# A change to a kernel

A Trainium2 kernel in Tile. Each change is traced through the code before it is run; then its result is given, and at the end why.

## The inputs

From the reference program:

~~~python
D_MODEL = 1024
BATCH = 1
SEQ = 512
DEPTH = 2
N_META = 16
MIX_WIDTH = D_MODEL
FOX_WIDTH = MIX_WIDTH // 2
RET_WIDTH = MIX_WIDTH - FOX_WIDTH
FOX_HEAD_DIM = 64
FOX_HEADS = FOX_WIDTH // FOX_HEAD_DIM
RET_HEADS = 4
RET_HEAD_DIM = RET_WIDTH // RET_HEADS
D_FF = -(-8 * D_MODEL // (3 * 256)) * 256
BLOCK_Q = 128
RET_CHUNK = 128
ROPE_BASE = 10000.0
EPS = 1e-6
FGATE_BIAS_MEAN = 3.0
RET_LOG_GAMMA = tuple(math.log(1.0 - 2.0 ** (-5 - h)) for h in range(RET_HEADS))
IN_SIZES = (FOX_WIDTH, FOX_WIDTH, FOX_WIDTH, FOX_HEADS, RET_WIDTH, RET_WIDTH, RET_WIDTH, RET_WIDTH)
IN_COLS = sum(IN_SIZES)
SPLIT_POINTS = tuple(int(v) for v in np.cumsum(IN_SIZES)[:-1])
kernel_name = "hymba_fox_retnet_hybrid"
_drawn_inputs = setup_inputs
def setup_inputs(seed: int = 0) -> dict:
    key = jax.random.key(seed)
    ks = jax.random.split(key, 12)
    f32 = jnp.float32
    x = jax.random.normal(ks[0], (BATCH, SEQ, D_MODEL), f32)
    meta_tokens = jax.random.normal(ks[1], (N_META, D_MODEL), f32)
    attn_norm = 1.0 + 0.02 * jax.random.normal(ks[2], (DEPTH, D_MODEL), f32)
    w_in = jax.random.normal(ks[3], (DEPTH, D_MODEL, IN_COLS), f32) * D_MODEL ** -0.5
    b_fgate = FGATE_BIAS_MEAN + 0.5 * jax.random.normal(ks[4], (DEPTH, FOX_HEADS), f32)
    ret_gn = 1.0 + 0.02 * jax.random.normal(ks[5], (DEPTH, RET_WIDTH), f32)
    w_out = jax.random.normal(ks[6], (DEPTH, MIX_WIDTH, D_MODEL), f32) * MIX_WIDTH ** -0.5
    ffn_norm = 1.0 + 0.02 * jax.random.normal(ks[7], (DEPTH, D_MODEL), f32)
    w_gate = jax.random.normal(ks[8], (DEPTH, D_MODEL, D_FF), f32) * D_MODEL ** -0.5
    w_up = jax.random.normal(ks[9], (DEPTH, D_MODEL, D_FF), f32) * D_MODEL ** -0.5
    w_down = jax.random.normal(ks[10], (DEPTH, D_FF, D_MODEL), f32) * D_FF ** -0.5
    final_norm = 1.0 + 0.02 * jax.random.normal(ks[11], (D_MODEL,), f32)
    return {"x": x, "meta_tokens": meta_tokens, "attn_norm": attn_norm, "w_in": w_in,
            "b_fgate": b_fgate, "ret_gn": ret_gn, "w_out": w_out, "ffn_norm": ffn_norm,
            "w_gate": w_gate, "w_up": w_up, "w_down": w_down, "final_norm": final_norm}
def setup_inputs(seed=0):
    import zlib
    import numpy as np
    out = dict(_drawn_inputs(seed))
    spreads = {}
    factors = {'ret_gn': 4.224, 'ffn_norm': 2.727, 'final_norm': 2.824}
    for name, (base, spread) in spreads.items():
        noise = np.random.default_rng([zlib.crc32(name.encode()), seed]).standard_normal(out[name].shape)
        drawn = base * np.exp(spread * noise) if base else spread * noise
        out[name] = __import__('jax').numpy.asarray(drawn.astype(out[name].dtype))
    for name, factor in factors.items():
        out[name] = (out[name] * factor).astype(out[name].dtype)
    return out
~~~

## The kernel

This version passes the check below. Parts that the changes do not touch are left out, as marked.

~~~python
import math
from contextlib import ExitStack
import numpy as np
import concourse.bass as bass
import concourse.tile as tile
from concourse import mybir
from concourse._compat import with_exitstack
F32 = mybir.dt.float32
F32R = mybir.dt.float32r
AF = mybir.ActivationFunctionType
ALU = mybir.AluOpType
D = 1024
NK = D // 128
SEQ = 512
META = 16
T = SEQ + META
DEPTH = 2
FH = 8
FP = FH // 2
RH = 4
DFF = 2816
NF = DFF // 128
ROUNDS = ((0, 2), (2, 6), (6, 10), (10, 14), (14, 18), (18, 22))
PLAIN = 2
SEVENTHS = (1, 2, 3, 4)
SEVEN = (0, 1, 2, 3)
HB = NK // 2
EPS = 1e-6
NBLK = SEQ // 128
TP = 128 * (NBLK + 1)
GAMMA = tuple(1.0 - 2.0 ** (-5 - h) for h in range(RH))
# ... lines 32 to 37 stand in the diff
    const = ctx.enter_context(tc.tile_pool(name="const", bufs=1))
# ... lines 39 to 46 stand in the diff
    pick = const.tile([32 + FH, FH], F32, name="pick")
    vec = const.tile([128, vecs.shape[1]], F32, name="vec")
# ... lines 49 to 52 left out
    wide = tmp.tile([128, T], F32R, name="wide", tag="sg", bufs=1)[:, 0:512]
    nc.vector.memset(wide.bitcast(F32), 1.0)
    epsc = const.tile([128, 1], F32, name="epsc")
    nc.vector.memset(epsc, EPS)
    onec = const.tile([128, 1], F32, name="onec")
# ... lines 58 to 64 stand in the diff
            old, cm = phase.pop(side)
            cm.__exit__(None, None, None)
            phase.pop(old)
        if name:
            cm = tc.tile_pool(name=name, bufs=1, side=side, reuse_waits="tile")
            phase[side] = name, cm
            phase[name] = cm.__enter__()
    def enter_att(l):
# ... lines 73 to 111 left out
    def sv(t, real, p0=0, p1=128):
        if real:
            return t[p0:p1, META:T]
        return t[p0:p1, 0:T].rearrange("p (a b) -> p a b", a=2)
    def pv(ps, real, p0=0, p1=128):
        if real:
            return ps[p0:p1, 0, 0:SEQ]
        return ps[p0:p1, :, 0:HALF]
# ... lines 120 to 125 left out
    def split(hi, lo, src, pinned=False):
        return [pin(f, pinned).ins for f in (nc.scalar.copy(hi, src), nc.vector.tensor_sub(lo, src, hi.bitcast(F32)))]
    jobs = []
    later = set()
    def fetch(j):
        job = jobs[j]
        if "load" in job:
            job["load"]()
        elif "raw" not in job:
            n = job["src"].shape[1]
            job["raw"] = wp.tile([128, NK, 128], F32, name="raw", tag="raw", bufs=4)
# ... lines 137 to 145 stand in the diff
        job = jobs[j]
        fetch(j)
# ... lines 148 to 161 stand in the diff
            c0 = job["split"]
            c1 = min(n, c0 + (2 if j < 2 and c0 < 4 else 4))
            size, hi, lo = job["w"][c0 // job["w"][0][0]]
            o = c0 % size
            hi, lo = hi[:, o:o + c1 - c0], lo[:, o:o + c1 - c0]
            marks, after, before = job["after"] or (None, None, None)
# ... lines 168 to 174 left out
    def dense_steps(src, parts, pool=False, banks=False, ahead=(1, 4), own=None, wait=None, far=False, after=None):
        j = len(jobs)
        jobs.append({"src": src, "pool": pool, "own": own, "after": after})
        def chunk(k0, k, n, xs, cols, ps, done):
            def go():
# ... lines 180 to 184 left out
                size = jobs[j]["w"][0][0]
                _, hi, lo = jobs[j]["w"][(k0 + k) // size]
# ... lines 187 to 192 left out
                if k == n - 1:
                    done(ps[0]) if wait is None else wait.append((ps[0], done))
                for half, at_step in enumerate(ahead):
                    if k0 + k == at_step:
# ... lines 197 to 202 stand in the diff
            ps = []
            steps += [chunk(k0, k, n, xs, cols, ps, done) for k in range(n)]
        return steps
    def run(steps):
        for f in steps:
            f()
    def late(f):
        later.add(f)
        return f
    def spread(steps, a, b):
        d = (b - a) / max(len(steps) - 1, 1)
        return [(a + (i + (0.8 if f in later else 0)) * d, f) for i, f in enumerate(steps)]
    def merge(base, *placed):
        todo = sorted((p for group in placed for p in group), key=lambda p: p[0])
        out = []
        for i, f in enumerate(base):
            while todo and todo[0][0] <= i:
# ... lines 220 to 229 stand in the diff
    def tt(name, dt=F32):
        tag, bufs = tags[name]
        return tmp.tile([128, T], dt, name=name, tag=tag, bufs=bufs)
    def at(tag, dt=F32R, shape=(128, T), bufs=None):
        return phase["att"].tile(list(shape), dt, name=tag, tag=tag, bufs=bufs)
    def fft(tag, dt=F32R, shape=(128, T), bufs=None):
        return phase["ffn"].tile(list(shape), dt, name=tag, tag=tag, bufs=bufs)
    def col_parts(src, cols, pinned=False):
# ... lines 238 to 247 left out
    def col_rstd(parts, n, cols, rname, pinned=False, aside=False, mark=None):
# ... lines 249 to 272 left out
    FULL = ((0, HALF), (HALF, T))
    REAL = ((META, T),)
# ... lines 275 to 278 left out
    def scale_split(st, gcol, cols, then=None):
# ... lines 280 to 293 left out
    def squares(st, cols, pinned=False, att=True):
# ... lines 295 to 313 left out
    def rstd(st, cols, rname="R", pinned=False):
# ... lines 315 to 317 left out
    V_ATTN, V_FFN, V_FIN, V_GN = 0, 2 * NK, 4 * NK, 5 * NK
    ROWS = ((0, 64), (64, 128))
# ... lines 320 to 322 left out
    def gate_weights(l, st, pinned=False):
# ... lines 324 to 344 left out
        for ps, (c0, c1) in zip(psf, FULL):
# ... lines 346 to 377 left out
    def fox_dense(l, g, ly, real, st):
        QC = REAL if real else FULL
        first = l + g == 0
# ... lines 381 to 426 left out
        return [dense_steps(w_in[l, 3 * g + i], [(0, lambda k: ly["x"][k], NK, c, f)], g > 0 or (i == 2 and not first), i == 2,
                            ((), (6, 6))[i] if first and i < 2 else (1, 4), own if first and i == 2 else None, ly["wait"] if first and i < 2 else None)
# ... lines 429 to 451 left out
            pt = take(pm_tiles, "pm") if b < 0 else p_tiles[0][:, PSTEP * b:PSTEP * b + nk]
# ... lines 453 to 532 left out
                    nc.tensor.transpose(rb[:, 128 * b:128 * b + 128], st["rows"][:, 128 * b:128 * b + 128], idt)
# ... lines 534 to 537 left out
        steps = []
# ... lines 539 to 553 left out
    KOFF = (0, 128, 256, 384, SEQ)
    KLEN = (128, 128, 128, 128, META)
    def ret_dense(l, hd, ly, real, st, which, other):
        QC = REAL if real else FULL
        def rope_done(nm, rl):
            def go(ps):
                xsw = tt("xsw")
                nc.scalar.copy(sv(xsw, rl, 0, 64), pv(ps, rl, 64, 128))
                nc.scalar.copy(sv(xsw, rl, 64, 128), pv(ps, rl, 0, 64))
                nc.vector.tensor_mul(sv(xsw, rl), sv(xsw, rl), sv(ly["sr"], rl))
                t1 = tt("tq")
                nc.vector.tensor_mul(sv(t1, rl), pv(ps, rl), sv(ly["cr"], rl))
                nc.vector.tensor_add(sv(t1, rl), sv(t1, rl), sv(xsw, rl))
                th = at(nm + "h")
                tl = at(nm + "l")
                split(sv(th, rl), sv(tl, rl), sv(t1, rl))
                st[nm] = (th, tl)
# ... lines 571 to 592 left out
        job = {"q": (0, QC, rope_done("rq", real)), "k": (1, FULL, rope_done("rk", False)),
               "v": (2, FULL, v_done), "g": (3, QC, g_done)}
# ... lines 595 to 597 left out
        QC = REAL if real else FULL
        qlo = META if real else 0
        kept = {}
# ... lines 601 to 692 left out
                            st["rest"] = nc.vector.tensor_sub(sv(sl, real), sv(sq, real), sv(sh, real).bitcast(F32)).ins
# ... lines 694 to 719 left out
    def add_h(m, real, after=None):
        def go(ps):
            if isinstance(ps, list):
                for t, (c0, c1) in zip(ps, REAL if real else FULL):
                    nc.vector.tensor_add(h[m][:, c0:c1], t[:, 0:c1 - c0], h[m][:, c0:c1])
            else:
                with tc.high_priority():
                    add = nc.vector.tensor_add(sv(h[m], real), pv(ps, real), sv(h[m], real))
                if after is not None:
                    after["added", m] = add.ins
        return go
    def out_proj(l, rnd, mix, real, after=None):
        cols = REAL if real else FULL
        xs = lambda k: mix[k]["mix"]
# ... lines 734 to 736 left out
        return sum([dense_steps(w_out[l, rnd, m2], [(4 * s, xs, 4, cols, add_h(2 * m2 + s, real, after[0] if after else None)) for s in range(2)],
                                rnd == 0 or m2 < 3, rnd == 1 and m2 == 1, () if rnd == 1 and m2 == 3 else (1, 4),
                                spent(m2) if rnd == 1 and 0 < m2 < 3 else None, far=rnd == 1 and m2 == 1, after=after[m2] if after and m2 else None) for m2 in range(NK // 2)], [])
    def ffn(l, st, real, last):
        QC = REAL if real else FULL
        t0 = META if real else 0
        w = (T - t0) // 2
        HC = ((t0, t0 + w), (t0 + w, T))
# ... lines 745 to 751 stand in the diff
        def act_tile(f):
            return fft(f"ah{f % 8}"), fft(f"al{f % 8}")
        def g_done(f):
            def go(ps):
                sg = tt("sg")
                if isinstance(ps, list):
                    for v, (c0, c1) in zip(ps, QC):
                        nc.vector.scalar_tensor_tensor(sg[:, c0:c1], v[:, 0:c1 - c0], RSC, st["R"][:, c0:c1],
                                                       ALU.mult, ALU.mult)
                else:
                    nc.vector.scalar_tensor_tensor(sv(sg, real), pv(ps, real), RSC, sv(st["R"], real), ALU.mult, ALU.mult)
                silu(sv(sg, real))
                sgs[f] = sg
            return go
        def u_done(f):
            def go(ps):
                u = tt("tq")
                with tc.high_priority() if f == PLAIN - 1 else ExitStack():
                    nc.vector.scalar_tensor_tensor(sv(u, real), pv(ps, real), RSC, sv(st["R"], real), ALU.mult, ALU.mult)
                nc.vector.tensor_mul(sv(u, real), sv(u, real), sv(sgs[f], real))
                fh, fl = act_tile(f)
                split(sv(fh, real), sv(fl, real), sv(u, real))
                acts[f] = (fh, fl)
            return go
        def x_forms(k):
# ... lines 777 to 791 left out
            return go
        def t_form(i):
            return lambda k: [t[:, k % 2, i] for t in st["t"][k // 2]]
# ... lines 795 to 817 stand in the diff
                        nc.tensor.matmul(bank()[:, 0:b.shape[-1]], a[:, o + k, :], b, start=(fresh and k == 0 and i == 0),
# ... lines 819 to 824 stand in the diff
            return [i for i in SEVENTHS if ROUNDS[i][0] <= f < ROUNDS[i][1]]
        def token_forms(f, u2):
            r = seventh(f)[0]
            f0 = ROUNDS[r][0]
            k = (f - f0) % 2
            first = [two(t)[:, 1] for t in acts[f0 + k]]
# ... lines 831 to 849 left out
        def fourth_form(r, k):
            if k == 0:
                forms[r] = [tt("sqh", F32R), tt("sql", F32R)]
            c, d = (halves[k][:, i] for i in range(2))
            hi, lo = forms[r, 4, k] = [two(t)[:, k] for t in forms[r]]
            nc.vector.tensor_sub(c, c, d)
            split(hi, lo, c)
        def form(r, n):
            return lambda k: forms[r, n, k]
# ... lines 859 to 934 stand in the diff
                if "a" not in self.t:
# ... lines 936 to 944 stand in the diff
                with tc.high_priority() if self.f == PLAIN else ExitStack():
# ... lines 946 to 956 stand in the diff
                splits(hi, lo, a[:, HB:NK])
# ... lines 958 to 967 stand in the diff
            def keep(self, i):
                def go():
                    z, y, x = (self.bank(n)()[:, 0:w] for n in "zyx")
                    with tc.high_priority():
                        if i == 0:
                            nc.scalar.copy(z, x)
                        elif i == 1:
                            self.t["e"] = fft("e", F32, (128, 272), 2)[:, 0:w]
                            nc.scalar.copy(self.t["e"], y)
                        elif i == 2:
                            nc.vector.tensor_add(y, x, self.t["e"])
                        else:
                            nc.vector.tensor_add(self.t["e"], x, self.t["e"])
                return go
# ... lines 982 to 985 left out
                    nc.vector.scalar_tensor_tensor(two(sg), self.t["zy"][:, :, 0:w], RSC, two(st["R"]), ALU.mult, ALU.mult)
# ... lines 987 to 989 left out
            def done(self):
# ... lines 991 to 1000 left out
                if self.f - ROUNDS[seventh(self.f)[0]][0] < 2:
                    split(two(fh)[:, 0], two(fl)[:, 0], u2[:, 0])
                else:
                    split(fh[:, c], fl[:, c], u[:, c])
# ... lines 1005 to 1020 stand in the diff
                if t:
                    return
# ... lines 1023 to 1072 stand in the diff
            units[f + 1] = Unit(f + 1)
            heads[f + 1] = units[f + 1].head()
            return heads[f + 1][0]
        steps = []
        fills = []
        for r, (f0, f1) in enumerate(ROUNDS):
            for f in range(f0, f1):
# ... lines 1080 to 1087 stand in the diff
                    heads = {i: u.head() for i, u in units.items()}
                    steps += [s for i in range(2) for t in heads.values() for s in t[i]]
# ... lines 1090 to 1127 stand in the diff
            na, nb = PA[1] - PA[0], PB[1] - PB[0]
            fin = {}
            adds = []
            def add_part(m, c0, c1, bank):
                def go():
                    adds.append((m, bank()))
                    if c0 == t0 and m == 0:
                        return
                    for i, ps in adds:
                        f = nc.vector.tensor_add(h[i][:, c0:c1], ps[:, 0:c1 - c0], h[i][:, c0:c1])
                        if c0 > t0:
                            pin(f)
                    adds.clear()
                return go
            rnd = []
            for c0, c1 in (PA, PB):
                for m in range(NK):
                    ps = []
                    def bank(ps=ps, m=m, c0=c0):
                        if not ps:
                            if c0 == t0 and m < 2:
                                if "pair" not in fin:
                                    fin["pair"] = psum()
                                ps.append(fin["pair"][:, m])
# ... lines 1152 to 1158 stand in the diff
                nc.scalar.activation(fin["ya"][m // HB][:, m % HB], h[m][:, ca], AF.Copy, scale=gf[:, m:m + 1])
            def scale_b(*ms):
# ... lines 1161 to 1253 left out
            places = [(end, after_a)] + [(end + n * (i + 1), f) for i, f in enumerate(
                (after_0, after_1, after_2, after_3, after_4, after_5, after_6, after_7))]
            steps += merge(rnd, places)
        for i in range(HB):
            steps.insert(NK + 4 + 7 * i, x_forms(i))
# ... lines 1259 to 1265 stand in the diff
        real = l == DEPTH - 1
        QC = REAL if real else FULL
        ly, ff = {"wait": []}, {}
        fox = [{} for _ in range(FP)]
        ret = [{} for _ in range(RH)]
# ... lines 1271 to 1283 left out
        plan = []
# ... lines 1285 to 1311 left out
        def more_ring(i):
            return lambda: convert(ff["first"][i])
# ... lines 1314 to 1322 left out
        def aside():
            for i, (ps, done) in enumerate(ly["wait"]):
                t = tt("tq")
                pin(nc.scalar.copy(sv(t, False), pv(ps, False)))
                ly["wait"][i] = t, done
            convert(4, NK, True)
        def scaled():
# ... lines 1330 to 1336 stand in the diff
            plan += [lambda: squares(ly, FULL)] + q[:7] + stats + q[7:] + gates + sums + k
        plan += v + [ropes]
        def ret_places(hd, *places):
            f = rs[hd]
            return list(zip(places, (f[0], f[1], f[2], f[4], f[3], f[5], f[6], f[7], f[8], f[9])))
        for g in range(2):
            main, rest = fs[g]
# ... lines 1344 to 1347 left out
        main, rest = fs[2]
# ... lines 1349 to 1351 left out
        main, rest = fs[3]
# ... lines 1353 to 1357 left out
        plan += merge(base, spread(main, 2, 46.5), spread(rest, 51, 56),
                      ret_places(2, 26, 23.5, 24.5, 32, 28, 33.5, 36, 56.5, 40.5, 57.5),
                      ret_places(3, 52, 45.5, 47.5, 57.5, 54.9, 58.5, 60, 64.1, 63, 64.2))
# ... lines 1361 to 1373 stand in the diff
    cos, sin = np.cos(ang), np.sin(ang)
    rope = np.stack([np.concatenate([cos, cos], 0), np.concatenate([-sin, sin], 0)]).astype(np.float32)
# ... lines 1376 to 1383 left out
def kernel(x, meta_tokens, attn_norm, w_in, b_fgate, ret_gn, w_out, ffn_norm, w_gate, w_up, w_down, final_norm):
# ... lines 1385 to 1391 left out
    cols = []
# ... lines 1393 to 1398 left out
    cols = np.concatenate(cols)
# ... lines 1400 to 1405 left out
    order = [0, 4, 1, 5, 2, 6, 3, 7]
# ... lines 1407 to 1412 left out
        "w_gate": tiles(a["w_gate"]),
        "w_up": tiles(a["w_up"]),
# ... lines 1415 to 1424 left out
    for n, v in ins.items():
        v = np.ascontiguousarray(v)
        arrays[n] = v
        args.append(nc.dram_tensor(n, v.shape, mybir.dt.from_np(v.dtype), kind="ExternalInput").ap())
    args.append(nc.dram_tensor("out_t", (NK, 128, SEQ), F32, kind="ExternalOutput").ap())
# ... lines 1430 to 1434 left out
~~~

## The check

Each version is built for the chip and then run in the instruction-level simulator with its race detector on. The run must end, and the outputs must be finite and agree with the reference within bounds. A version can fail by a data race, a semaphore race, a deadlock, NaN or inf, wrong values, a read of memory that it has not written, or a refusal by the build. The simulator fills memory that was never written with NaN and refuses most reads of bytes that still belong to an earlier tile. Tile gives a tile its slot at its first write; tiles of one tag take their slots in the order in which the code first writes them, while other ready work may be reordered; a deadlock over slots is found when the kernel is built.

## Change 1, to the kernel above

~~~diff
--- before.py
+++ after.py
@@ -32,6 +32,8 @@
 NEG = -1.0e30
 HALF = T // 2
 PSTEP = 416
+UP = 0
+LEAD = 14
 @with_exitstack
 def hybrid_kernel(ctx, tc, x_t, w_in, w_fl, w_out, w_gate, w_up, w_down, vecs, b_fg, rope, decay, mask, ident, out_t):
     nc = tc.nc
@@ -39,8 +41,6 @@
     state = ctx.enter_context(tc.tile_pool(name="state", bufs=1))
     wp = ctx.enter_context(tc.tile_pool(name="wp", bufs=2))
     tmp = ctx.enter_context(tc.tile_pool(name="tmp", bufs=2))
-    psd = ctx.enter_context(tc.tile_pool(name="psd", bufs=2, space=bass.MemoryType.PSUM))
-    psa = ctx.enter_context(tc.tile_pool(name="psa", bufs=4, space=bass.MemoryType.PSUM))
     h = [state.tile([128, T], F32, name=f"h{k}") for k in range(NK)]
     idt = const.tile([128, 128], F32, name="idt")
     msk = const.tile([128, T], F32, name="msk")
@@ -58,7 +58,7 @@
     nc.vector.memset(onec, 1.0)
     nc.gpsimd.memset(msk[:, 0:T - 128], 0.0)
     p_tiles, t_tiles, pm_tiles, v_tiles, end_tiles, q_tiles, k_tiles, f_tiles = [], [], [], [], [], [], [], []
-    rot = {"pm": 0}
+    rot = {"pm": 0, "": 0}
     phase = {}
     def enter(name, side="left"):
         if side in phase:
@@ -137,9 +137,12 @@
             if j > 1:
                 nc.sync.dma_start(job["raw"], job["src"]) if n == NK else \
                     nc.sync.dma_start(job["raw"][:, 0:n], job["src"])
-    def wring(tag):
-        pool = phase["ring"] if tag[0] == "f" else wp
-        return pool.tile([128, NK, 128], F32R, name=tag, tag=tag, bufs=3 if tag[0] == "f" else 2)
+    def slot(i):
+        pool, n, size = (phase["ring"], f"f{i - 2}", HB) if i > 1 else (wp, f"{i}", NK)
+        return [pool.tile([128, size, 128], F32R, name=p + n, tag=p + n, bufs=1) for p in ("whi", "wlo")]
+    def wring():
+        rot[""] += 1
+        return slot((rot[""] - 1) % 2)
     def convert(j, upto=NK, pinned=False):
         if j >= len(jobs):
             return
@@ -148,14 +151,14 @@
         if "make" in job:
             if "w" not in job:
                 n = job["n"]
-                hi, lo = (wring(job["ring"] + p) for p in ("whi", "wlo"))
+                hi, lo = slot(job["slot"])
                 job["w"] = [(NK, hi, lo)]
                 job["make"](hi[:, 0:n], lo[:, 0:n])
             return
         n = job["src"].shape[1]
         if "w" not in job:
             job["w"] = job["own"]() if job["own"] else \
-                [(NK, *[wring(i) for i in ("whi", "wlo")])]
+                [(NK, *wring())]
             job["split"] = 0
         sub = nc.gpsimd.tensor_sub if job["pool"] else nc.vector.tensor_sub
         while job["split"] < min(n, upto):
@@ -197,6 +200,7 @@
                         convert(j + 1, 4 * half + 4)
                         if far:
                             convert(j + 2, 4 * half + 4)
+            go.use = j, 2
             return go
         steps = []
         for k0, xs, n, cols, done in parts:
@@ -220,10 +224,27 @@
                 out.append(todo.pop(0)[1])
             out.append(f)
         return out + [f for _, f in todo]
-    def psum():
-        return psd.tile([128, 2, 512], F32, name="psd", tag="psd")
-    def psum_a():
-        return psa.tile([128, 512], F32, name="psa", tag="psa")
+    def banks(ffn):
+        for cm in reversed(phase.pop("banks", [])):
+            cm.__exit__(None, None, None)
+        if ffn is None:
+            return
+        phase["banks"] = cms = [tc.tile_pool(name=n, bufs=k, space=bass.MemoryType.PSUM, reuse_waits="tile") for n, k in (("psd", 2), ("psa", 4))]
+        for n, cm in zip(("psd", "psa"), cms):
+            phase[n] = cm.__enter__()
+        rot.update(psd=0, psa=0, ffn=ffn)
+    def bank_tile(key, n, i, shape):
+        tag, bufs = key, n
+        if rot["ffn"]:
+            if i is None:
+                rot[key] += 1
+                i = rot[key] - 1
+            tag, bufs = f"{key}{i % n}", 1
+        return phase[key].tile([128, *shape], F32, name=tag, tag=tag, bufs=bufs)
+    def psum(i=None):
+        return bank_tile("psd", 2, i, (2, 512))
+    def psum_a(i=None):
+        return bank_tile("psa", 4, i, (512,))
     tags = {"tq": ("w", 4), "xsw": ("w", 4), "sq": ("w", 4), "sd": ("w", 4), "ol": ("w", 4), "z": ("w", 4),
             "z2": ("w", 4), "sqh": ("sqh", 1), "sql": ("sql", 1), "ge": ("nwt", 1), "r": ("w", 4),
             "sg": ("sg", 1), "R": ("R", 1), "nwt": ("nwt", 1), "ss": ("nwt", 1)}
@@ -745,7 +766,6 @@
         xs = lambda k: st["x"][k]
         sgs, acts = {}, {}
         held = []
-        turns = [len(jobs)]
         halves, forms = {}, {}
         def two(t):
             return t[:, t0:T].rearrange("p (a b) -> p a b", a=2)
@@ -795,23 +815,46 @@
         def x_block(row, col):
             c0, c1 = HC[col]
             return lambda k: [t[:, c0:c1] for t in st["x"][HB * row + k]]
-        def add_job(ring=None, **job):
-            job["ring"] = "f" if ring == "f" or ring is None and turns[0] % 2 else ""
-            turns[0] += ring is None
+        def add_job(**job):
             jobs.append(job)
             return len(jobs) - 1
-        def need(j):
-            for i in range(j, min(j + jobs[j].get("reach", 3), len(jobs))):
-                if i <= j or "make" in jobs[i]:
-                    convert(i)
+        def place_jobs(steps):
+            clock, first, final = [0], {}, {}
+            for n, s in enumerate(steps):
+                j, cost = getattr(s, "use", (None, 0))
+                clock.append(clock[-1] + cost)
+                first.setdefault(j, n)
+                final[j] = n
+            first.pop(None)
+            free = dict.fromkeys(range(5), -1)
+            begin = {}
+            order = sorted(first, key=first.get)
+            whole = [j for j in order if jobs[j].get("n") == NK]
+            for i, j in enumerate(order):
+                if "make" not in jobs[j]:
+                    for s in ((2, 3), (UP,), (), (1 - UP,))[i]:
+                        free[s] = final[j]
+                    continue
+                some = (UP,) if j in whole else [s for s in free if s != UP or first[j] > final[whole[-1]]]
+                s = jobs[j]["slot"] = min(some, key=free.get)
+                n = first[j]
+                while n > free[s] + 1 and clock[n] > clock[first[j]] - LEAD:
+                    n -= 1
+                begin.setdefault(n, []).append(j)
+                free[s] = final[j]
+            def both(js, s):
+                def go():
+                    for j in js:
+                        convert(j)
+                    s()
+                return go
+            return [both(begin[n], s) if n in begin else s for n, s in enumerate(steps)]
         def splits(hi, lo, src):
             nc.scalar.copy(hi, src)
             nc.vector.tensor_sub(lo, src, hi.bitcast(F32))
         def product(j, o, x, bank, fresh, final, n=HB, done=None):
             def chunk(k):
                 def go():
-                    if k == 0:
-                        need(j)
                     _, hi, lo = jobs[j]["w"][0]
                     xh, xl = x(k)
                     for i, (a, b) in enumerate(((hi, xh), (hi, xl), (lo, xh))):
@@ -819,6 +862,7 @@
                                          stop=(k == n - 1 and i == 2), skip_group_check=not (fresh and final))
                     if k == n - 1 and done:
                         done()
+                go.use = j, 1
                 return go
             return [chunk(k) for k in range(n)]
         def seventh(f):
@@ -859,76 +903,84 @@
         def act_block(f0, row, col):
             return lambda k: [two(t)[:, col] for t in acts[f0 + 2 * row + k]]
         class Pair:
-            def __init__(self, r, p):
-                self.r, self.p = r, p
+            def __init__(self, r, p, other):
+                self.r, self.p, self.other = r, p, other
                 self.f0, self.f1 = ROUNDS[r]
                 self.t = {}
-                self.w1 = add_job("f", load=self.load, make=self.make1, n=NK)
-            def rest(self):
-                self.w2 = add_job(load=self.load, make=self.make2, n=6)
+                self.j = [add_job(load=self.load, make=m, n=n) for m, n in ((self.make1, 4), (self.make2, 4), (self.make3, 4), (self.make4, 2))]
             def load(self):
                 if "r" not in self.t:
                     t = self.t["r"] = wp.tile([128, NK, 128], F32, name="raw", tag="raw", bufs=4)
                     for i in range(2):
                         nc.sync.dma_start(t[:, HB * i:HB * i + HB], w_down[l, 2 * self.p + i, :, self.f0:self.f1])
             def make1(self, hi, lo):
+                splits(hi, lo, self.t["r"][:, 0:4])
+            def make2(self, hi, lo):
                 r = self.t["r"]
                 s = self.t["s"] = fft("S", F32, (128, HB, 128), 2)
-                splits(hi[:, 0:4], lo[:, 0:4], r[:, 0:4])
                 nc.vector.tensor_add(s[:, 2:4], r[:, 4:6], r[:, 6:8])
                 nc.vector.tensor_sub(s[:, 0:2], s[:, 2:4], r[:, 0:2])
-                splits(hi[:, 4:8], lo[:, 4:8], s)
-            def make2(self, hi, lo):
+                splits(hi, lo, s)
+            def make3(self, hi, lo):
+                r = self.t["r"]
+                nc.vector.tensor_sub(r[:, 4:6], r[:, 0:2], r[:, 4:6])
+                splits(hi, lo, r[:, 4:8])
+            def make4(self, hi, lo):
                 r, s = self.t["r"], self.t["s"]
-                nc.vector.tensor_sub(r[:, 4:6], r[:, 0:2], r[:, 4:6])
-                splits(hi[:, 0:4], lo[:, 0:4], r[:, 4:8])
                 nc.vector.tensor_sub(r[:, 2:4], r[:, 2:4], s[:, 0:2])
-                splits(hi[:, 4:6], lo[:, 4:6], r[:, 2:4])
+                splits(hi, lo, r[:, 2:4])
+            def home(self, n):
+                if n in (1, 6, 5):
+                    return shared()[:, self.p, (1, 6, 5).index(n)]
+                i, col = {2: (0, 0), 3: (0, 1), 4: (1, 0), 7: (1, 1)}[n]
+                return two(h[2 * self.p + i])[:, col]
             def bank(self, n):
                 def go():
                     if n not in self.t:
-                        if n == "x":
-                            self.t["x"] = psum_a()
+                        if n in (6, 5):
+                            ps = self.t["both"] = psum(self.other())
+                            self.t[6], self.t[5] = ps[:, 0], ps[:, 1]
                         else:
-                            ps = self.t["zy"] = psum()
-                            self.t["z"], self.t["y"] = ps[:, 0], ps[:, 1]
+                            self.t[n] = psum_a(spare(n in (2, 4)))
                     return self.t[n]
                 return go
-            def keep(self):
-                z, x = (self.bank(n)()[:, 0:w] for n in "zx")
-                with tc.high_priority():
-                    nc.scalar.copy(z, x)
-            def add(self, i, col, n):
+            def move(self, n, back):
                 def go():
-                    o = two(h[2 * self.p + i])
+                    self.bank(n)()
+                    if n in (6, 5):
+                        o, v = shared()[:, self.p, 1:3], self.t["both"][:, :, 0:w]
+                    else:
+                        o, v = self.home(n), self.t[n][:, 0:w]
                     with tc.high_priority():
-                        if col is None:
-                            nc.vector.tensor_add(o, self.t["zy"][:, :, 0:w], o)
-                        else:
-                            nc.vector.tensor_add(o[:, col], self.t[n][:, 0:w], o[:, col])
+                        nc.scalar.copy(o, v) if back else nc.scalar.copy(v, o)
                 return go
             def steps(self):
-                x, y, z = (self.bank(n) for n in "xyz")
-                r, b = self.r, lambda row, col: act_block(self.f0, row, col)
-                return (product(self.w1, 0, b(0, 0), x, True, False, 2, self.keep),
-                        product(self.w1, 4, form(r, 2), x, False, False, 2, self.add(0, 1, "x")),
-                        product(self.w1, 2, b(1, 0), z, False, True, 2),
-                        product(self.w1, 6, form(r, 1), y, True, False, 2, self.add(1, 1, "y")),
-                        product(self.w2, 0, form(r, 3), x, False, False, 2, self.add(1, 1, "x")),
-                        product(self.w2, 4, b(1, 1), y, False, True, 2, self.add(0, None, "zy")),
-                        product(self.w2, 2, form(r, 4), x, False, True, 2, self.add(1, 0, "x")))
+                b = lambda row, col: act_block(self.f0, row, col)
+                first = self.r == SEVENTHS[0]
+                x = {1: (0, 0, b(0, 0)), 2: (0, 2, b(1, 0)), 6: (1, 0, form(self.r, 2)), 5: (1, 2, form(self.r, 1)),
+                     7: (2, 0, form(self.r, 3)), 4: (2, 2, form(self.r, 4)), 3: (3, 0, b(1, 1))}
+                fresh = lambda n: first and n in (1, 6, 5)
+                return ({n: product(self.j[j], o, t, self.bank(n), fresh(n), True, 2, None if n == 6 else self.move(n, True)) for n, (j, o, t) in x.items()},
+                        {n: [] if fresh(n) else [self.move(n, False)] for n in x})
+            def join(self):
+                g = {n: self.home(n) for n in range(1, 8)}
+                for o, x, y in ((2, 2, 1), (1, 1, 6), (5, 1, 5), (3, 3, 5), (1, 1, 7), (4, 4, 1), (7, 7, 5)):
+                    nc.vector.tensor_add(g[o], g[x], g[y])
+        def shared():
+            if "shared" not in st:
+                st["shared"] = fft("pp", F32, (128, NK // 2, 3, w))
+            return st["shared"]
+        def spare(i):
+            return st["order"][2 + i]
         class Unit:
             def __init__(self, f):
                 self.f = f
                 self.t = {}
-                self.w1 = add_job(load=self.load, make=self.make1, n=NK)
+                self.w1 = [add_job(load=self.load, make=self.make1(i), n=HB) for i in range(2)]
             def second(self):
                 self.w2 = add_job(load=self.load, make=self.make2, n=NK)
             def third(self):
-                self.w3 = add_job(load=self.load, make=self.make3, n=NK)
-            def rest(self):
-                self.second()
-                self.third()
+                self.w3 = [add_job(load=self.load, make=self.make3(i), n=HB) for i in range(2)]
             def last(self):
                 self.w4 = add_job(load=self.load, make=self.make4, n=HB)
             def load(self):
@@ -936,9 +988,11 @@
                     for n, src, pool, tag, bufs in (("a", w_gate, wp, "raw", 4), ("b", w_up, phase["ffn"], "fraw", 2)):
                         self.t[n] = pool.tile([128, NK, 128], F32, name=tag, tag=tag, bufs=bufs)
                         nc.sync.dma_start(self.t[n], src[l, self.f])
-            def make1(self, hi, lo):
-                with tc.issue_after(st["ready"]) if self.f == PLAIN else ExitStack():
-                    splits(hi, lo, self.t["a"])
+            def make1(self, i):
+                def go(hi, lo):
+                    with tc.issue_after(st["ready"]) if self.f == PLAIN else ExitStack():
+                        splits(hi, lo, self.t["a"][:, HB * i:HB * i + HB])
+                return go
             def make2(self, hi, lo):
                 a, b = self.t["a"], self.t["b"]
                 s = self.t["s"] = fft("S", F32, (128, NK, 128), 2)
@@ -946,11 +1000,14 @@
                     nc.vector.tensor_add(s[:, HB:NK], b[:, 0:HB], b[:, HB:NK])
                     nc.vector.tensor_sub(s[:, 0:HB], s[:, HB:NK], a[:, 0:HB])
                     splits(hi, lo, s)
-            def make3(self, hi, lo):
-                a, b = self.t["a"], self.t["b"]
-                with tc.high_priority(60) if self.f == PLAIN else ExitStack():
-                    nc.vector.tensor_sub(b[:, 0:HB], a[:, 0:HB], b[:, 0:HB])
-                    splits(hi, lo, b)
+            def make3(self, i):
+                def go(hi, lo):
+                    a, b = (self.t[n][:, HB * i:HB * i + HB] for n in "ab")
+                    with tc.high_priority(60) if self.f == PLAIN else ExitStack():
+                        if i == 0:
+                            nc.vector.tensor_sub(b, a, b)
+                        splits(hi, lo, b)
+                return go
             def make4(self, hi, lo):
                 a, s = self.t["a"], self.t["s"]
                 nc.vector.tensor_sub(a[:, HB:NK], a[:, HB:NK], s[:, 0:HB])
@@ -958,10 +1015,12 @@
             def bank(self, n):
                 def go():
                     if n not in self.t:
+                        if "order" not in st:
+                            st["order"], st["zy"] = [rot["psa"] + i for i in range(4)], rot["psd"]
                         if n == "x":
-                            self.t["x"] = psum_a()
+                            self.t["x"] = psum_a(st["order"][self.f % 2])
                         else:
-                            ps = self.t["zy"] = psum()
+                            ps = self.t["zy"] = psum(st["zy"] + self.f)
                             self.t["z"], self.t["y"] = ps[:, 0], ps[:, 1]
                     return self.t[n]
                 return go
@@ -1005,16 +1064,16 @@
                 token_forms(self.f, u2)
             def head(self):
                 x, z = (self.bank(n) for n in "xz")
-                return (product(self.w1, 0, x_block(0, 0), x, True, False, done=self.keep(0)),
-                        product(self.w1, HB, x_block(1, 0), z, False, True))
+                return (product(self.w1[0], 0, x_block(0, 0), x, True, False, done=self.keep(0)),
+                        product(self.w1[1], 0, x_block(1, 0), z, False, True))
             def rows(self):
                 x, y = (self.bank(n) for n in "xy")
                 return (product(self.w2, HB, t_form(0), y, True, False, done=self.keep(1)),
                         product(self.w2, 0, t_form(2), x, False, False),
-                        product(self.w3, 0, t_form(1), x, False, False, done=self.keep(3)),
+                        product(self.w3[0], 0, t_form(1), x, False, False, done=self.keep(3)),
                         product(self.w4, 0, x_block(1, 1), y, False, True, done=self.gated),
-                        product(self.w3, HB, t_form(3), x, False, True, done=self.done))
-        def down_job(p, f0, f1):
+                        product(self.w3[1], 0, t_form(3), x, False, True, done=self.done))
+        def down_jobs(p, f0, f1):
             n = f1 - f0
             t = {}
             def load():
@@ -1023,50 +1082,49 @@
                 t["r"] = wp.tile([128, NK, 128], F32, name="raw", tag="raw", bufs=4)
                 for s in range(2):
                     nc.sync.dma_start(t["r"][:, s * n:s * n + n], w_down[l, 2 * p + s, :, f0:f1])
-            return add_job(load=load, make=lambda hi, lo: splits(hi, lo, t["r"][:, 0:2 * n]), n=2 * n)
-        def down(j, s, m, f0, f1, banks, kept=False):
+            def job(s, k):
+                return add_job(load=load, make=lambda hi, lo: splits(hi, lo, t["r"][:, s * n:s * n + k * n]), n=k * n)
+            return [job(0, 2)] if 2 * n <= HB else [job(s, 1) for s in range(2)]
+        def quarter(j, p, f0, i, col):
+            t = {}
+            o = two(h[2 * p + i])[:, col]
+            def bank():
+                if not t:
+                    t[0] = psum_a(spare(col))
+                return t[0]
+            def move(back):
+                def go():
+                    v = bank()[:, 0:w]
+                    with tc.high_priority():
+                        nc.scalar.copy(o, v) if back else nc.scalar.copy(v, o)
+                return go
+            return [move(False)], product(j, 2 * i, lambda k: [two(t)[:, col] for t in acts[f0 + k]], bank, False, True, 2, move(True))
+        def apply(p):
+            a, b = two(h[2 * p]), two(h[2 * p + 1])
+            nc.vector.tensor_sub(a[:, 1], a[:, 1], b[:, 1])
+            nc.vector.tensor_sub(b[:, 0], b[:, 0], b[:, 1])
+        def down(j, m, f0, f1):
             n = f1 - f0
             ps = []
-            def place():
-                ps.append([psum_a() for _ in HC] if banks else psum())
-                with tc.high_priority():
-                    if banks:
-                        for v, (c0, c1) in zip(ps[0], HC):
-                            nc.scalar.copy(v[:, 0:w], h[m][:, c0:c1])
-                    else:
-                        nc.scalar.copy(ps[0][:, :, 0:w], two(h[m]))
             def chunk(k):
                 def go():
                     if k == 0:
-                        need(j)
-                        if not kept:
-                            ps.append([psum_a() for _ in HC] if banks else psum())
-                    t = ps[0] if banks else [ps[0][:, b] for b in range(2)]
-                    cols = QC if real and not banks and not kept else HC
+                        ps.append(psum())
+                    cols = QC if real else HC
                     _, hi, lo = jobs[j]["w"][0]
                     fh, fl = acts[f0 + k]
                     for i, (a, b) in enumerate(((hi, fh), (hi, fl), (lo, fh))):
-                        for v, (c0, c1) in zip(t, cols):
-                            nc.tensor.matmul(v[:, 0:c1 - c0], a[:, s * n + k, :], b[:, c0:c1],
-                                             start=(k == 0 and i == 0 and not kept), stop=(k == n - 1 and i == 2), skip_group_check=kept)
+                        for v, (c0, c1) in enumerate(cols):
+                            nc.tensor.matmul(ps[0][:, v, 0:c1 - c0], a[:, k, :], b[:, c0:c1], start=(k == 0 and i == 0), stop=(k == n - 1 and i == 2))
                     if k == n - 1:
-                        if kept:
-                            with tc.high_priority():
-                                if banks:
-                                    for v, (c0, c1) in zip(t, HC):
-                                        nc.scalar.copy(h[m][:, c0:c1], v[:, 0:w])
-                                else:
-                                    nc.scalar.copy(two(h[m]), ps[0][:, :, 0:w])
-                        elif banks:
-                            for v, (c0, c1) in zip(t, HC):
-                                nc.vector.tensor_add(h[m][:, c0:c1], v[:, 0:c1 - c0], h[m][:, c0:c1])
-                        else:
-                            nc.vector.tensor_add(sv(h[m], real), pv(ps[0], real), sv(h[m], real))
+                        nc.vector.tensor_add(sv(h[m], real), pv(ps[0], real), sv(h[m], real))
+                go.use = j, 2
                 return go
-            steps = [chunk(k) for k in range(n)]
-            return (place, steps) if kept else steps
+            return [chunk(k) for k in range(n)]
         def own():
-            return [(NK, wring("fwhi"), wring("fwlo"))]
+            return [(HB, *slot(i)) for i in (2, 3)]
+        def apart():
+            return [(HB, *[t[:, 0:HB * 128].rearrange("p (a b) -> p a b", a=HB) for t in act_tile(i)]) for i in (6, 7)]
         def follow(f):
             if f <= PLAIN or f + 1 == NF:
                 return []
@@ -1080,8 +1138,8 @@
                 if f < PLAIN:
                     if f == 0:
                         st["first"] = range(len(jobs), len(jobs) + 3)
-                    steps += dense_steps(w_gate[l, f], [(0, xs, NK, QC, g_done(f) if f else held.append)], banks=f == 1, own=own, far=f == 1, after=st["after"][2 * f])
-                    steps += dense_steps(w_up[l, f], [(0, xs, NK, QC, u_done(f))], own=None if f else own, far=f == 0, after=st["after"][1 + 2 * f])
+                    steps += dense_steps(w_gate[l, f], [(0, xs, NK, QC, g_done(f) if f else held.append)], banks=f == 1, own=apart if f else own, far=f == 1, after=st["after"][2 * f])
+                    steps += dense_steps(w_up[l, f], [(0, xs, NK, QC, u_done(f))], far=f == 0, after=st["after"][1 + 2 * f])
                     continue
                 if f == PLAIN:
                     units = {i: Unit(i) for i in (f, f + 1)}
@@ -1090,38 +1148,37 @@
                 u = units[f]
                 z = [] if f < PLAIN + 2 else heads[f][1]
                 p, g0, g1 = fills.pop(0)
-                seven = r - 1 in SEVENTHS and p in SEVEN
-                after = r - 1 in SEVENTHS and p + 1 in SEVEN or r in SEVENTHS and f == f1 - 1 and 0 in SEVEN
-                if seven:
-                    pair = Pair(r - 1, p)
-                    u.rest()
-                    pair.rest()
-                    u.last()
-                    jobs[u.w3]["reach"] = 5 if after else 4
-                    d, (y, x2, x3, y2, x4) = pair.steps(), u.rows()
-                    steps += d[0] + y + x2 + z + [u.keep(2)] + d[2] + d[1] + d[3] + x3 + d[4] + y2 + d[5] + d[6] + follow(f) + x4
-                    if r in SEVENTHS and f == f1 - 1:
-                        steps += [lambda r=r, k=k: fourth_form(r, k) for k in range(2)]
-                    continue
                 u.second()
-                j = down_job(p, g0, g1)
-                jobs[j]["reach"] = 4 if after else 3
                 u.third()
                 u.last()
-                (p0, d0), (p1, d1) = (down(j, s, 2 * p + s, g0, g1, b, True)
-                                      for s, b in enumerate((not real or f < PLAIN + 2, f == PLAIN)))
                 y, x2, x3, y2, x4 = u.rows()
-                i = (g1 - g0) // 2
-                steps.insert(len(steps) - HB, p0)
-                steps += d0[:i] + y + x2 + z + [u.keep(2), p1] + d0[i:] + d1[:i] + x3 + d1[i:] + y2 + follow(f) + x4
+                k2 = [u.keep(2)]
+                if r - 1 in SEVENTHS:
+                    pair = Pair(r - 1, p, lambda f=f: st["zy"] + f + 1)
+                    d, b = pair.steps()
+                    late = [[lambda r=r, k=k: fourth_form(r, k)] if r in SEVENTHS and f == f1 - 1 else [] for k in range(2)]
+                    steps += b[1] + b[2] + y + b[6] + x2 + d[1] + d[2] + z + k2 + b[7] + d[6] + d[5] + d[7] + b[4] + x3 + y2 + b[3] + d[4] + late[0] + follow(f) + x4 + d[3] + late[1]
+                    if r - 1 == SEVENTHS[-1]:
+                        steps.append(pair.join)
+                    continue
+                j = down_jobs(p, g0, g1)[0]
+                (b0, d0), (b1, d1), (b2, d2), (b3, d3) = (quarter(j, p, g0, i, c) for i in range(2) for c in range(2))
+                if f == PLAIN:
+                    steps += b0 + b1 + y + x2 + k2 + d0 + d1 + b2 + x3 + b3 + y2 + d2 + x4 + d3
+                else:
+                    steps += b0 + b1 + y + x2 + d0 + z + k2 + b2 + d1 + b3 + follow(f) + x3 + y2 + d2 + x4 + d3
+                steps.append(lambda p=p: apply(p))
             fills = [(p, f0, f1) for p in range(NK // 2)]
         n = f1 - f0
-        js = [down_job(p, f0, f1) for p, _, _ in fills]
+        js = [j for p, _, _ in fills for j in down_jobs(p, f0, f1)]
+        def turn_banks():
+            rot["psa"], rot["psd"] = st["order"][3], st["zy"] + NF
+        steps.append(turn_banks)
         def woven(groups, n0):
             g = groups[:n0]
             return [f for p in g for f in p[:-1]] + [p[-1] for p in g] + [f for p in groups[n0:] for f in p]
         if not last:
-            steps += woven([down(js[p], s, 2 * p + s, f0, f1, False) for p in range(NK // 2) for s in range(2)], 2)
+            steps += woven([down(js[m], m, f0, f1) for m in range(NK)], 2)
         else:
             PA, PB = (t0, t0 + 272), (t0 + 272, T)
             ca, cb = slice(*PA), slice(*PB)
@@ -1152,7 +1209,7 @@
                             else:
                                 ps.append(psum_a())
                         return ps[0]
-                    rnd.append(product(js[m // 2], m % 2 * n, lambda k, c0=c0, c1=c1: [t[:, c0:c1] for t in acts[f0 + k]],
+                    rnd.append(product(js[m], 0, lambda k, c0=c0, c1=c1: [t[:, c0:c1] for t in acts[f0 + k]],
                                    bank, True, True, n, add_part(m, c0, c1, bank)))
             rnd = woven(rnd, 5)
             def scale_a(m):
@@ -1259,7 +1316,7 @@
         steps.insert(NK + 4, lambda: g_done(0)(held[0]))
         steps.insert(NK + 4, lambda: rstd(st, QC))
         steps.insert(4, lambda: squares(st, QC, False, False))
-        return steps
+        return place_jobs(steps)
     gf = const.tile([128, NK], F32, name="gf")
     nc.vector.tensor_scalar_mul(gf, vec[:, V_FIN:V_FIN + NK], RSC)
     def layer(l):
@@ -1330,7 +1387,7 @@
             t, done = ly["wait"].pop(0)
             done(t)
         sums = [lambda: forget_sums(l, ly)]
-        plan = [lambda: enter_att(l), start]
+        plan = [lambda: banks(False), lambda: enter_att(l), start]
         if l == 0:
             plan += [lambda: squares(ly, FULL, True, False)] + qk[:-2] + [first_parts] + gates + qk[-2:] + stats + [aside] + sums + [scaled] * 2
         else:
@@ -1361,13 +1418,14 @@
         plan += [start_ring, op[3], op[7], op[11], op[15]] + op[16:28] + [more_ring(1)] + op[28:]
         ff["after"] = [(ret[3], "gated", "mixed"), (ret[3], "gated", ("added", 6)), (ff, "ready", None), (ff, "ready", None)]
         up = ffn(l, ff, real, real)
-        plan += [lambda: enter("ffn"), start_ffn, more_ring(2)] + up
+        plan += [lambda: enter("ffn"), lambda: banks(True), start_ffn, more_ring(2)] + up
         return plan
     plan = [f for l in range(DEPTH) for f in layer(l)]
     with tc.manual_schedule(engines={mybir.EngineType.PE}):
         run(plan)
     enter(None, "right")
     enter(None)
+    banks(None)
 def _tables():
     inv = (np.float32(10000.0) ** (-np.arange(0, 128, 2, dtype=np.float32) / np.float32(128))).astype(np.float32)
     ang = np.arange(T, dtype=np.float32)[None, :] * inv[:, None]
~~~

### Trace

1. Hunks in order.
 - `UP = 0`, `LEAD = 14`: constants for job placement.
 - The fixed `psd`/`psa` PSUM pools go; `banks()` opens them per phase.
 - `rot` gains `""`. `wring(tag)` becomes `slot(i)`: tags `whi0/wlo0`, `whi1/wlo1` (8 columns) in `wp`, and `f0..f2` forms (4 columns) in `ring`, `bufs=1`.
 - `convert` uses `slot(job["slot"])`. Dense chunks get `go.use = j, 2`.
 - `psum`/`psum_a` take an index; in the FFN phase each bank has its own tag.
 - `need`/`reach` go; `place_jobs` schedules conversions.
 - `Pair` is rewritten: seven separate sums, with `home`, `move`, `join` and a new tile `pp`.
 - `Unit` weights `w1` and `w3` split into half-size jobs; its banks are named by index.
 - `down_jobs`, `quarter`, `apply`, a simpler `down`, `apart`, and new step orders.
 - `place_jobs(steps)` is returned; `banks(False)` and `banks(True)` enter the plan, and `banks(None)` is called after `run(plan)`.

2. PSUM space and tags. `psd` is 2 tiles of 2 banks and `psa` is 4 of 1 bank, eight banks in both modes. In FFN mode the tags are `psd0..1` and `psa0..3` with one buffer each: again eight. `banks` exits the old pools in reverse before opening new ones. `rot["ffn"]` is set by `lambda: banks(False)`, the plan's first entry. Closed.

3. SBUF. The ring held 3 x 2 x 4096 = 24576 bytes and now holds 3 x 2 x 2048 = 12288. `wp` keeps 2 x 2 x 4096. `pp` is 4 x 3 x w floats; w = 264 gives 12672 bytes. Growth is 384 bytes, spread over pools whose total cannot be formed. `apart` takes 512 of the 528 columns of `ah6/al6/ah7/al7`, which exist already. Not grounds for a fault.

4. Weight slots. The dense jobs take (2,3), slot 0, none, slot 1; `free` for slot 4 stays -1, so the first unit job gets slot 4. The gate for f = 1 has `far`, which may convert that job early, and slot 4 is then unused. The up weights of f = 0 come from `wring()`, which matches slot `UP` only if `rot[""]` is even there; that count depends on `own` functions left out, so nothing is concluded from it.

5. Conversion order. Could `make4` of a `Pair` run before `make2` sets `self.t["s"]`? Jobs are handled by first use; each picks the slot in `some` with the lowest `free` (whole jobs only `UP`), and `n` stops at `free[s] + 1` or 14 units before first use. `make2` (first used in `d[6]`) is chosen before `make3` (`d[7]`) and `make4` (`d[3]`), with a slot free no later. Equal positions append in the same order. For a `Unit`, `w2` waits only for the previous `x2` on slot 0, long before `w3` can start, so `b` is read whole before `make3(0)` overwrites its first half. Closed.

6. Order of PSUM first writes in a `Pair` step. `spare(0)` serves 1, 7, 3; `spare(1)` serves 2, 4. The sequence is `b[1] b[2] ... d[1] d[2] ... b[7] ... d[7] b[4] ... b[3] d[4] ... d[3]`. Sum 7 opens after 1 has moved out, 4 after 2, 3 after 7. Sums 6 and 5 use psd index `zy + f + 1`, which the next unit takes in `follow(f)`; `d[5]` has moved both out by then. The quarters follow the same pattern: `b2` after `d0`, `b3` after `d1`. No cycle of slots appears.

7. Written-bits. `move(n, False)` seeds a bank by ScalarE, then matmuls run without `start`. The Trainium skill's PSUM page says that ScalarE writes leave the bits alone and that such a matmul adds only where a bit is set. For psd, bank [:,0] had the dense gate and up products and bank [:,1] the unit's `y` with `start`. For psa, `order[2]` and `order[3]` are the two banks last given out; the gate of f = 1 covers columns 0:w on both in the full layer. For the last layer the earlier user of one is in left-out lines. Not decided there.

8. The seven products. `load` puts row 2p+i at columns 4i..4i+3, so A11 = r[0:2], A12 = r[2:4], A21 = r[4:6], A22 = r[6:8]. `make2` gives S1 = A21+A22 in columns 2:4 and S2 = S1-A11 in 0:2. `make3` gives S3 = A11-A21 and A22. `make4` gives S4 = A12-S2. Products: P1 = A11 B11, P2 = A12 B21, P6 = S2 form2, P5 = S1 form1, P7 = S3 form3, P4 = A22 form4, P3 = S4 B22. The offsets in `x` select these. The removed schedule fixes what each output needs:
 - C11 = P1+P2
 - C12 = P1+P6+P5+P3 (`add(0, 1, "x")` before P7, then `zy`)
 - C21 = P1+P6+P7+P4
 - C22 = P1+P6+P7+P5
 P7 is not part of C12.

9. Where the residual sits. `home` maps 2 to (0,0), 3 to (0,1), 4 to (1,0), 7 to (1,1) of `h`; 1, 6 and 5 live in `pp`, started fresh in round 1, so they carry no residual. Let the values after the quarters of round 0 be H11, H12, H21, H22. Then `apply` does `nc.vector.tensor_sub(a[:, 1], a[:, 1], b[:, 1])`, making H12-H22, and `tensor_sub(b[:, 0], b[:, 0], b[:, 1])`, making H21-H22. Question: does `join` give H22 back to both?

10. `join` by hand, with g3 = H12-H22+P3, g4 = H21-H22+P4, g7 = H22+P7:
 - (2,2,1): g2 = H11+P2+P1, right.
 - (1,1,6): g1 = P1+P6.
 - (5,1,5): g5 = P1+P6+P5.
 - (3,3,5): g3 = H12-H22+P3+P1+P6+P5. H22 is still missing, and no later triple writes 3.
 - (1,1,7): g1 = P1+P6+H22+P7.
 - (4,4,1): g4 = H21+P4+P1+P6+P7, right.
 - (7,7,5): g7 = H22+P7+P1+P6+P5, right.
 So the subtraction for g4 is undone through g7, while the one for g3 is not.

11. Could another place add H22? `apply(p)` is appended once for each p, at f = 2..5 where r-1 = 0 is not in `SEVENTHS`. In rounds 2 to 5 `move` only carries g3 in and out around P3. `steps.append(pair.join)` runs at r-1 = 4, once per p. After it, `down` and `add_part` add only the last round's product. Within step 8's algebra no product holds the residual. The second token half of every even tile `h[2p]` therefore loses `h[2p+1]`'s second half as it stood after round 0. These are residual-stream values of ordinary size, not rounding, and they go through layer 1 and the final norm into the output. All terms are finite.

12. Remaining places, briefly. `down` uses one job per m, so `js[m]` has eight entries, and `product(js[m], 0, ...)` matches them. `shared()` is first written by `move(1, True)` and by the move of `both` before any read, since fresh seeds are empty lists. `both[:, :, 0:w]` and `pp[:, p, 1:3]` agree in shape and in the order 6, 5. ScalarE and VectorE operands are fp32 and legal in PSUM. VectorE reads at most one PSUM input.

13. Weighing. The missing H22 in g3 is certain on every schedule and comes from printed lines alone. The wring parity and the last layer's written-bits rest on left-out lines and are only possible; the first could end the build earlier. The forecast is a run that ends with finite outputs that disagree with the reference.

Verdict before the run: it gives wrong values (chance of passing: 4 in 100).

### Result

The version deadlocked.

~~~text
DeadlockException: Deadlock detected!
Tile whi0_17179 (needed by I-17181, InstTensorCopy from kernel.py::853) is waiting for a slot of tag 'whi0' (without tag= or offset=, a tile's tag is its name) of pool 'wp' (bufs=1); all of that tag's slots are held by whi0_17025.
Tile whif1_17200 (needed by I-17202, InstTensorCopy from kernel.py::853) is waiting for a slot of tag 'whif1' (without tag= or offset=, a tile's tag is its name) of pool 'ring' (bufs=1); all of that tag's slots are held by whif1_17047.
Tile whi1_17218 (needed by I-17220, InstTensorCopy from kernel.py::853) is waiting for a slot of tag 'whi1' (without tag= or offset=, a tile's tag is its name) of pool 'wp' (bufs=1); all of that tag's slots are held by whi1_17063.
If the tiles on a line above must be live at the same time, raise bufs= for their tag or give some of them another tag.
  line 1488, in kernel: with tile.TileContext(nc) as tc:
~~~

## Trying a fix

The message shows `whi0`, `whif1` and `whi1` each waiting for an earlier tile to be released. In the last layer, `rnd` runs all eight `js[m]` over `PA`, then the same eight over `PB`. So job 0 lives past the first use of job 7: eight half jobs, five slots. `place_jobs` then picks slots whose `free[s]` lies after `first[j]`; three jobs must wait, as printed. PE, in program order, reaches job 5 before the `PB` products that would release its slot. Splitting `down_jobs` per row set it off: four whole jobs had fitted five slots. A repair needs short lives; separate `PB` jobs give them without reordering the tail. Trace step 10's wrong subtraction in `apply` is mended too: only `b[:, 0]` regains H22.

~~~diff
--- before.py
+++ after.py
@@ -1101,6 +1101,5 @@
             return [move(False)], product(j, 2 * i, lambda k: [two(t)[:, col] for t in acts[f0 + k]], bank, False, True, 2, move(True))
         def apply(p):
-            a, b = two(h[2 * p]), two(h[2 * p + 1])
-            nc.vector.tensor_sub(a[:, 1], a[:, 1], b[:, 1])
+            b = two(h[2 * p + 1])
             nc.vector.tensor_sub(b[:, 0], b[:, 0], b[:, 1])
         def down(j, m, f0, f1):
@@ -1171,5 +1170,5 @@
             fills = [(p, f0, f1) for p in range(NK // 2)]
         n = f1 - f0
-        js = [j for p, _, _ in fills for j in down_jobs(p, f0, f1)]
+        js = [j for _ in range(2 if last else 1) for p, _, _ in fills for j in down_jobs(p, f0, f1)]
         def turn_banks():
             rot["psa"], rot["psd"] = st["order"][3], st["zy"] + NF
@@ -1210,5 +1209,5 @@
                                 ps.append(psum_a())
                         return ps[0]
-                    rnd.append(product(js[m], 0, lambda k, c0=c0, c1=c1: [t[:, c0:c1] for t in acts[f0 + k]],
+                    rnd.append(product(js[m + (NK if c0 > t0 else 0)], 0, lambda k, c0=c0, c1=c1: [t[:, c0:c1] for t in acts[f0 + k]],
                                    bank, True, True, n, add_part(m, c0, c1, bank)))
             rnd = woven(rnd, 5)
~~~

Each tail job now serves one product. `woven(rnd, 5)` keeps five jobs open together, which fill the five slots exactly; every later job starts after those have ended. The second set takes new `raw` tiles after the first set's splits and adds no SBUF. With one subtraction left in `apply`, `join` yields all four residual blocks. The main risk is a wrong value from seeded PSUM banks in the last layer, whose earlier users are left out. Chance of passing: 76 in 100.

The patched version passed the check.

The run confirms that the deadlock is gone and the outputs agree with the reference; the patched version was not run on a chip. It cures the fault by giving each tail product its own job. It gives up reusing the last round's down weights between the two passes of the last layer, where they are now loaded and split twice. Short lives are not the only repair, as the try has it: the message also names more buffers, which would take SBUF, or other tags. No run tested the `apply` hunk alone.

## Why change 1 failed

Tiles that are live together need separate slots; the code's `bufs=1` tags and the message give the rule. `place_jobs` orders conversions but never requires a free slot. Before the change, `turns` alternated whole jobs between a pool with two buffers and one with three.

The second rule concerns the fault that the build did not reach: whatever is subtracted before a chain of sums must be added back before the result is used, and P7, which carries H22, enters only the lower row.

On a chip. The build stops while the instructions are being ordered, so no program exists and nothing reaches a chip.

The trace in hindsight. Step 12 is true as far as it goes but stopped short: "`js[m]` has eight entries, and `product(js[m], 0, ...)` matches them." It checked the index but not how long each weight tile lives, though the loops over both passes are printed.

Step 5 made the same omission: its "`n` stops at `free[s] + 1`" leaves out that `n` starts at `first[j]`, which may already lie below that bound, and then the slot is not free. Step 6 checked slot cycles for PSUM only, and step 4 placed only the dense jobs and the first unit job.

Steps 9 to 11 named a second fault, and the algebra holds. The patched version deletes that subtraction and passes, but no run showed its effect alone, since the first build stopped and the patch made both repairs at once. Step 13 therefore ranked wrong values above a build-time failure that was just as certain.

To carry over. When a change splits tiles or assigns their slots by first and last use, count the tiles live together across every pass that reuses them against the slots, and check what the placer does when none is free. A tile index that matches says nothing about its lifetime.
